# A change to a kernel

A Trainium2 kernel in Tile for eight cores. Each change is traced through the code before it is run; then its result is given, and at the end why.

## The inputs

From the reference program:

~~~python
D_MODEL = 2048
BATCH = 1
SEQ = 256
DEPTH = 1
RET_HEADS = 8
RET_DK = 128
RET_DV = 256
RET_CHUNK = 128
POOL_WINDOWS = (2, 4, 8, 16)
POOL_GROUPS = len(POOL_WINDOWS)
POOL_DIM = 1024
POOL_GDIM = POOL_DIM // POOL_GROUPS
N_BRANCH = 2
PEER_HEADS = 8
PEER_NKEYS = 128
PEER_N_EXPERTS = PEER_NKEYS * PEER_NKEYS
PEER_DKEY = 256
PEER_DHALF = PEER_DKEY // 2
PEER_TOPK = 16
PEER_BLOCK = 128
ROPE_BASE = 10000.0
EPS = 1e-6
Q_DIM = RET_HEADS * RET_DK
V_DIM = RET_HEADS * RET_DV
SPLITS = (Q_DIM, Q_DIM, V_DIM, V_DIM, POOL_DIM, N_BRANCH * D_MODEL)
IN_COLS = sum(SPLITS)
kernel_name = "hybrid_retention_pool_peer_block"
_drawn_inputs = setup_float32
def setup_float32(seed: int = 0) -> dict:
    key = jax.random.key(0)
    ks = jax.random.split(key, 16)
    f32 = jnp.float32
    nrm = lambda k, shape, scale: jax.random.normal(k, shape, f32) * scale
    return {
        "x": nrm(ks[0], (BATCH, SEQ, D_MODEL), 1.0),
        "norm1_w": 1.0 + nrm(ks[1], (DEPTH, D_MODEL), 0.02),
        "w_in": nrm(ks[2], (DEPTH, D_MODEL, IN_COLS), D_MODEL ** -0.5),
        "w_ret_o": nrm(ks[3], (DEPTH, V_DIM, D_MODEL), V_DIM ** -0.5),
        "w_pool_lin": nrm(ks[4], (DEPTH, POOL_GROUPS, POOL_GDIM, POOL_GDIM), POOL_GDIM ** -0.5),
        "pool_scale": 1.0 + nrm(ks[5], (DEPTH, POOL_DIM), 0.1),
        "w_pool_o": nrm(ks[6], (DEPTH, POOL_DIM, D_MODEL), POOL_DIM ** -0.5),
        "w_out": nrm(ks[7], (DEPTH, D_MODEL, D_MODEL), D_MODEL ** -0.5),
        "norm2_w": 1.0 + nrm(ks[8], (DEPTH, D_MODEL), 0.02),
        "peer_w_q": nrm(ks[9], (DEPTH, D_MODEL, PEER_HEADS * PEER_DKEY), D_MODEL ** -0.5),
        "peer_sub_keys": nrm(ks[10], (DEPTH, 2, PEER_NKEYS, PEER_DHALF), PEER_DHALF ** -0.5),
        "peer_u": nrm(ks[11], (DEPTH, PEER_N_EXPERTS, D_MODEL), D_MODEL ** -0.5),
        "peer_v": nrm(ks[12], (DEPTH, PEER_N_EXPERTS, D_MODEL), 0.5),
        "final_norm_w": 1.0 + nrm(ks[13], (D_MODEL,), 0.02),
    }
def setup_float32(seed=0):
    import zlib
    import numpy as np
    out = dict(_drawn_inputs(seed))
    spreads = {}
    factors = {}
    for name, (base, spread) in spreads.items():
        noise = np.random.default_rng([zlib.crc32(name.encode()), seed]).standard_normal(out[name].shape)
        drawn = base * np.exp(spread * noise) if base else spread * noise
        out[name] = __import__('jax').numpy.asarray(drawn.astype(out[name].dtype))
    for name, factor in factors.items():
        out[name] = (out[name] * factor).astype(out[name].dtype)
    return out
def setup_inputs():
    return {k: jnp.asarray(v).astype(jnp.bfloat16) for k, v in setup_float32(0).items()}
~~~

## The kernel

This version passes the check below. Lines that stand in the diff are not repeated here, as marked.

~~~python
import numpy as np
import ml_dtypes
from concourse import mybir
import concourse.bass as bass
bf = mybir.dt.bfloat16
f32 = mybir.dt.float32
u32 = mybir.dt.uint32
ACTF = mybir.ActivationFunctionType
OP = mybir.AluOpType
# ... lines 10 to 16 stand in the diff
        "w_pool_lin": (None, ("core_a", "core_b"), None, "hbm"),
        "pool_scale": (None, R8),
        "w_pool_o": (None, None, R8),
        "w_out": (None, None, R8),
        "norm2_w": (None, R8),
        "peer_w_q": (None, None, R8),
        "peer_u": (None, R8, None),
        "peer_v": (None, R8, None),
        "final_norm_w": (R8,),
    }
def _tables():
    b16 = ml_dtypes.bfloat16
    p = np.arange(128)
    half = 64
    inv = (10000.0 ** (-np.arange(half, dtype=np.float32) / half)).astype(np.float32)
    cosT = np.zeros((128, 2, 64), np.float32)
    sinT = np.zeros((128, 2, 64), np.float32)
    for tt in range(2):
        ang = (p + 128 * tt).astype(np.float32)[:, None] * inv[None]
        cosT[:, tt] = np.cos(ang)
        sinT[:, tt] = np.sin(ang)
    ident = np.eye(128, dtype=np.float32)
    sf = np.concatenate([cosT.reshape(128, -1), sinT.reshape(128, -1), ident], 1)
    iota128 = np.tile(np.arange(128, dtype=np.float32), (128, 1))
    iota16 = np.tile(np.arange(16, dtype=np.float32), (128, 1))
    sb = np.concatenate([ident, iota128, iota16, np.ones((128, 128), np.float32)], 1).astype(b16)
    cf = np.zeros((8, 128, 384 + 256), np.float32)
    cb = np.zeros((8, 128, 384 + 64), np.float32)
    t = np.arange(256)
    for c in range(8):
        lg = np.log(1.0 - 2.0 ** (-5.0 - c))
        d0 = t[None, :] - p[:, None]
        m0 = np.where(d0 >= 0, np.exp(lg * np.maximum(d0, 0)), 0.0)
        cf[c, :, 0:256] = m0 * 128.0 ** -0.5
        cf[c, :, 256:384] = m0[:, 0:128] * 128.0 ** -0.5
        w = 2 ** (c // 2 + 1)
        cnt = np.minimum(t + 1, w)
        cf[c, :, 384:640] = (1.0 / cnt)[None]
        band = np.zeros((256, 256))
        for tq in range(256):
            lo = max(0, tq - w + 1)
            band[lo:tq + 1, tq] = 1.0
            band[tq, tq] -= cnt[tq]
        cb[c, :, 0:256] = band[0:128]
        cb[c, :, 256:384] = band[128:256, 128:256]
        for j in range(32):
            tok = 32 * c + j
            cb[c, tok % 128, 384 + (tok // 128) * 32 + j] = 1.0
    return sf.astype(np.float32), sb, cf.astype(np.float32), cb.astype(b16)
def kernel(tc, ins, outs):
    nc = tc.nc
    SP, ACT, V, PL, PE = nc.sync, nc.scalar, nc.vector, nc.gpsimd, nc.tensor
    G8 = [list(range(8))]
    sfT, sbT, cfT, cbT = _tables()
    d_sf = nc.inline_tensor(sfT, name="c_sf")
    d_sb = nc.inline_tensor(sbT, name="c_sb")
    d_cf = nc.inline_tensor(cfT, name="c_cf")
    d_cb = nc.inline_tensor(cbT, name="c_cb")
    pid = SP.partition_id()
    pida = ACT.partition_id()
    x, w_in = ins["x"], ins["w_in"]
    with tc.sbuf_pool(name="sb", bufs=1) as sb, tc.psum_pool(name="ps", bufs=1) as ps:
        def T(shape, dt, name, tag=None, bufs=None):
            kw = {}
            if bufs is not None:
                kw["bufs"] = bufs
            return sb.tile(shape, dt, name=name, tag=tag or name, **kw)
        def PB(name):
            return ps.tile([128, 512], f32, name=name, tag="big", bufs=5)
        def PTR(name):
            return ps.tile([128, 1024], bf, name=name, tag="tr", bufs=3)
        xn = T([128, 2, 2048], bf, "xn", "s8", 4)
        xv = x[0].rearrange("(a p) d -> p a d", p=128)
        SP.dma_start(out=xn[:, :, 0:1024], in_=xv[:, :, 0:1024])
        SP.dma_start(out=xn[:, :, 1024:2048], in_=xv[:, :, 1024:2048])
        sbc = T([128, 400], bf, "sbc")
        ACT.dma_start(out=sbc[:], in_=d_sb.ap()[:, 0:400])
# ... lines 94 to 114 stand in the diff
        cbc = T([128, 448], bf, "cbc")
        ACT.dma_start(out=cbc[:], in_=d_cb.ap()[bass.ds(pida, 1)].rearrange("o p f -> p (o f)"))
# ... lines 117 to 124 stand in the diff
        xo = T([128, 2, 256], bf, "xo")
# ... lines 126 to 133 stand in the diff
        def ldw8(name, key):
# ... lines 135 to 159 stand in the diff
        iota16 = sbc[:, 256:272]
        onesb = sbc[:, 272:400]
# ... lines 162 to 167 stand in the diff
        PL.memset(mhalf[:], -0.5)
        econ = T([128, 32], f32, "econ")
        PL.memset(econ[:], float(np.e))
        poolr = T([128, 8, 256], bf, "poolr")
        retr = T([128, 8, 512], bf, "retr")
        mixr = T([128, 8, 512], bf, "mixr")
# ... lines 174 to 186 stand in the diff
            def send(dst, src, sem, **kw):
                return cc.remote_dma_broadcast_einops(dst, src, remote_sem=sem, **kw)
            pt = PTR("pt_v")
            PE.transpose(pt[:, 0:32], vst[:], identb[0:32, 0:32])
# ... lines 191 to 196 stand in the diff
                ptv = pt[:].rearrange("p (k t) -> p k t", k=4)
                for k in range(4):
                    for tt in range(2):
                        kk = kb * 4 + k
                        PE.transpose(ptv[:, k, tt * 128:(tt + 1) * 128], xn[:, tt, kk * 128:(kk + 1) * 128], identb)
                if kb % 2 == 0:
                    V.tensor_tensor(xT[:, kb * 4:kb * 4 + 4, :], ptv, w1T[:, kb * 4:kb * 4 + 4].unsqueeze(2).to_broadcast([128, 4, 256]), OP.mult)
                else:
# ... lines 205 to 219 stand in the diff
                    V.tensor_scalar(dg[:, tt * 128:(tt + 1) * 128], identf, r[:, tt:tt + 1], None, OP.mult)
                pb = PB(name + "p")
                PE.matmul(pb[:, 0:256], lhsT=onesf[:], rhs=dg[:], start=True, stop=True)
                o = T([128, 256], f32, name)
                ACT.copy(o[:], pb[:, 0:256])
                return o
            pA = [PB(f"pA{tt}") for tt in range(2)]
            for k in range(16):
                for tt in range(2):
                    PE.matmul(pA[tt][:], lhsT=xT[:, k, tt * 128:(tt + 1) * 128], rhs=wA[k // 4][:, k % 4, :], start=(k == 0), stop=(k == 15))
            RB1 = row_bcast(rs1, "RB1")
            qk = []
            vn = []
            for tt in range(2):
                qkt = T([128, 4, 64], f32, f"qk{tt}", "f1", 8)
                ACT.activation(qkt[:], pA[tt][:, 0:256].rearrange("p (a f) -> p a f", a=4), ACTF.Copy, scale=rs1[:, tt:tt + 1])
                vt = T([128, 256], bf, f"vn{tt}")
                ACT.activation(vt[:], pA[tt][:, 256:512], ACTF.Copy, scale=rs1[:, tt:tt + 1])
                qk.append(qkt)
                vn.append(vt)
            qkT = T([128, 2, 256], bf, "qkT", "f1", 8)
            pt = PTR("pt_qk")
            for tt in range(2):
                a_ = T([128, 4, 64], f32, f"ra{tt}", "f1", 8)
                b_ = T([128, 4, 64], f32, f"rb{tt}", "f1", 8)
                o_ = T([128, 2, 2, 64], bf, f"ro{tt}", "f1", 8)
                V.tensor_tensor(a_[:], qk[tt][:], cosT[:, tt:tt + 1, :].to_broadcast([128, 4, 64]), OP.mult)
                PL.tensor_tensor(b_[:], qk[tt][:], sinT[:, tt:tt + 1, :].to_broadcast([128, 4, 64]), OP.mult)
                av = a_[:].rearrange("p (q h) f -> p q h f", q=2)
                bv = b_[:].rearrange("p (q h) f -> p q h f", q=2)
                V.tensor_tensor(o_[:, :, 0, :], av[:, :, 0, :], bv[:, :, 1, :], OP.subtract)
                V.tensor_tensor(o_[:, :, 1, :], bv[:, :, 0, :], av[:, :, 1, :], OP.add)
                for q in range(2):
                    PE.transpose(pt[:, q * 256 + tt * 128:q * 256 + tt * 128 + 128], o_[:, q].rearrange("p h f -> p (h f)"), identb)
            V.tensor_copy(qkT[:], pt[:, 0:512].rearrange("p (q t) -> p q t", q=2))
            pS = PB("pS")
            PE.matmul(pS[:, 0:256], lhsT=qkT[:, 1, 0:128], rhs=qkT[:, 0, :], start=True, stop=True)
            PE.matmul(pS[:, 256:384], lhsT=qkT[:, 1, 128:256], rhs=qkT[:, 0, 128:256], start=True, stop=True)
            sT = T([128, 384], bf, "sT", "f1", 8)
            V.tensor_tensor(sT[:], pS[:, 0:384], cfc[:, 0:384], OP.mult)
            pR = PB("pR")
            PE.matmul(pR[:, 0:256], lhsT=sT[:, 0:128], rhs=vn[0][:], start=True, stop=True)
            PE.matmul(pR[:, 256:512], lhsT=sT[:, 128:256], rhs=vn[0][:], start=True, stop=False)
            PE.matmul(pR[:, 256:512], lhsT=sT[:, 256:384], rhs=vn[1][:], start=False, stop=True)
            pB_ = [PB(f"pB{tt}") for tt in range(2)]
            for k in range(16):
                for tt in range(2):
                    PE.matmul(pB_[tt][:], lhsT=xT[:, k, tt * 128:(tt + 1) * 128], rhs=wB[k // 4][:, k % 4, :], start=(k == 0), stop=(k == 15))
            bst = T([128, 2, 6], f32, "bst")
            mv = T([128, 2, 2], f32, "mv")
            gn = T([128, 2, 256], f32, "gn", "f2", 5)
            for tt in range(2):
                V.bn_stats(bst[:, tt, :], pR[:, tt * 256:(tt + 1) * 256])
                V.bn_aggr(mv[:, tt, :], bst[:, tt, :])
            grs = T([128, 2], f32, "grs")
            PL.tensor_scalar(grs[:], mv[:, :, 1], EPS, None, OP.add)
            PL.tensor_tensor(grs[:], grs[:], mhalf[:], OP.pow)
            for tt in range(2):
                V.tensor_scalar(gn[:, tt, :], pR[:, tt * 256:(tt + 1) * 256], mv[:, tt, 0:1], grs[:, tt:tt + 1], OP.subtract, OP.mult)
            pinn = T([128, 2, 256], bf, "pinn", "f1", 8)
            sg = T([128, 2, 256], f32, "sg", "f2", 5)
# ... lines 281 to 290 stand in the diff
                PE.matmul(pP[:, j * 256 + 128:j * 256 + 256], lhsT=pinn[:, 1, j * 128:(j + 1) * 128], rhs=cbc[:, 256:384], start=False, stop=True)
            pooled = T([128, 2, 256], bf, "pooled", "f1", 8)
            V.tensor_tensor(pooled[:], pP[:].rearrange("p (j t) -> p j t", j=2), cfc[:, 384:640].unsqueeze(1).to_broadcast([128, 2, 256]), OP.mult)
            pL = PB("pL")
# ... lines 295 to 301 stand in the diff
            for j in range(2):
                for tt in range(2):
                    PE.transpose(pt[:, j * 256 + tt * 128:j * 256 + tt * 128 + 128], retn[:, tt, j * 128:(j + 1) * 128], identb)
            V.tensor_copy(retT[:], pt[:, 0:512])
# ... lines 306 to 312 stand in the diff
                for j in range(2):
# ... lines 314 to 325 stand in the diff
            ACT.copy(xoT[:], pt[:, 0:512].rearrange("p (j t) -> p j t", j=2))
            ACT.copy(skT[:], pt[:, 512:768].rearrange("p (j t) -> p j t", j=2))
            pYP = PB("pYP")
            for j in range(2):
# ... lines 330 to 360 stand in the diff
            zT = T([128, 2, 256], bf, "zT", "f1", 8)
            sq = T([128, 2, 256], bf, "sq", "f1", 8)
# ... lines 363 to 373 stand in the diff
                    PE.matmul(pQ1[:, tt:tt + 1], lhsT=sq[:, j, tt * 128:(tt + 1) * 128], rhs=onesb[:, 0:1], start=(j == 0), stop=(j == 1))
            ssp = T([128, 2], f32, "ssp")
            V.tensor_copy(ssp[:], pQ1[:, 0:2])
            n3 += send(z2r[:], ssp[:], S[3], repeat=AG)
            cc.wait_inc(S[3], n3, acquire=[zr[:], z2r[:]])
            ss2 = T([128, 2], f32, "ss2")
            V.tensor_reduce(ss2[:], z2r[:].rearrange("p r t -> p t r"), AX.X, OP.add)
            rs2 = rstd_of(ss2[:], "rs2")
            x1n = T([128, 2, 256], f32, "x1n")
            pt1 = PB("pt1")
# ... lines 384 to 396 stand in the diff
            for tt in range(2):
                for a in range(2):
                    o = (tt * 2 + a) * 128
                    PE.matmul(psc[:, o:o + 128], lhsT=qT[:, a, tt * 128:(tt + 1) * 128], rhs=skT[:, a, :], start=True, stop=True)
            s_sb = T([128, 2, 2, 128], f32, "s_sb", "f2", 5)
            for tt in range(2):
                ACT.activation(s_sb[:, tt], psc[:, tt * 256:(tt + 1) * 256].rearrange("p (a k) -> p a k", a=2), ACTF.Copy, scale=rs2[:, tt:tt + 1])
            gA = T([128, 16, 256], bf, "gA", "s8", 4)
            def ustep(i2):
                pa = PB(f"pU{i2}")
# ... lines 407 to 413 stand in the diff
            vals = T([128, 2, 2, 16], f32, "vals")
            idx = T([128, 2, 2, 16], u32, "idx")
            msg = T([128, 2, 3, 16], bf, "msg")
            best = T([128, 2, 16], f32, "best")
            pos = T([128, 2, 16], u32, "pos")
            NEG = -3.0e38
            for tt in range(2):
                for a in range(2):
                    s2 = T([128, 128], f32, f"s2_{tt}{a}", "s2", 2)
                    V.max(vals[:, tt, a, 0:8], s_sb[:, tt, a, :])
                    V.max_index(idx[:, tt, a, 0:8], vals[:, tt, a, 0:8], s_sb[:, tt, a, :])
                    V.match_replace(s2[:], vals[:, tt, a, 0:8], s_sb[:, tt, a, :], NEG)
                    V.max(vals[:, tt, a, 8:16], s2[:])
                    V.max_index(idx[:, tt, a, 8:16], vals[:, tt, a, 8:16], s2[:])
                cand = T([128, 16, 16], f32, f"cand{tt}", "cand", 1)
                cand2 = T([128, 256], f32, f"cand2{tt}", "cand2", 1)
                V.tensor_tensor(cand[:], vals[:, tt, 0, :].unsqueeze(2).to_broadcast([128, 16, 16]), vals[:, tt, 1, :].unsqueeze(1).to_broadcast([128, 16, 16]), OP.add)
                cf_ = cand[:].rearrange("p a b -> p (a b)")
                V.max(best[:, tt, 0:8], cf_)
                V.max_index(pos[:, tt, 0:8], best[:, tt, 0:8], cf_)
                V.match_replace(cand2[:], best[:, tt, 0:8], cf_, NEG)
                V.max(best[:, tt, 8:16], cand2[:])
                V.max_index(pos[:, tt, 8:16], best[:, tt, 8:16], cand2[:])
            idxb = T([128, 2, 2, 16], bf, "idxb")
            V.tensor_copy(idxb[:], idx[:])
            pab = T([128, 2, 2, 16], u32, "pab")
            V.tensor_scalar(pab[:, :, 0, :], pos[:], 4, None, OP.logical_shift_right)
            V.tensor_scalar(pab[:, :, 1, :], pos[:], 15, None, OP.bitwise_and)
            pabb = T([128, 2, 2, 16], bf, "pabb")
            V.tensor_copy(pabb[:], pab[:])
            eq = T([128, 4, 16, 16], bf, "eq", "f2", 5)
            V.tensor_tensor(eq[:], pabb[:].rearrange("p t a k -> p (t a) k").unsqueeze(3).to_broadcast([128, 4, 16, 16]), iota16.unsqueeze(1).unsqueeze(1).to_broadcast([128, 4, 16, 16]), OP.is_equal)
            V.tensor_tensor(eq[:], eq[:], idxb[:].rearrange("p t a k -> p (t a) k").unsqueeze(2).to_broadcast([128, 4, 16, 16]), OP.mult)
            with nc.allow_low_precision("indices below 128 are exact in bf16"):
                V.tensor_reduce(msg[:, :, 0:2, :], eq[:].rearrange("p (t a) k c -> p t a k c", t=2), AX.X, OP.add)
            eg = T([128, 2, 16], f32, "eg")
            es = T([128, 2], f32, "es")
            V.tensor_tensor(eg[:], best[:], best[:, :, 0:1].to_broadcast([128, 2, 16]), OP.subtract)
            PL.tensor_tensor(eg[:], econ[:].rearrange("p (t k) -> p t k", t=2), eg[:], OP.pow)
            V.tensor_reduce(es[:], eg[:], AX.X, OP.add)
            er = T([128, 2], f32, "er")
            V.reciprocal(er[:], es[:])
            V.tensor_tensor(msg[:, :, 2, :], eg[:], er[:].unsqueeze(2).to_broadcast([128, 2, 16]), OP.mult)
            n4 = send(msgr[:], msg[:].rearrange("p t c k -> p (t c k)"), S[4], repeat=AG)
            cc.wait_inc(S[4], n4, acquire=[msgr[:]])
            for i in range(4, 8):
                utrans(i)
            for i2 in range(3):
                ustep(i2)
            for i in range(8, 12):
                utrans(i)
            psel = PB("psel")
            mvr = T([128, 6, 8, 16], bf, "mvr")
            V.tensor_copy(mvr[:], msgr[:].rearrange("p r (g k) -> p g r k", g=6))
            for c in range(3):
                for tt in range(2):
                    PE.matmul(psel[:, c * 32:(c + 1) * 32], lhsT=mvr[:, tt * 3 + c].rearrange("p r k -> p (r k)"), rhs=cbc[:, 384 + tt * 32:384 + tt * 32 + 32], start=(tt == 0), stop=(tt == 1))
            sel = T([128, 3, 32, 2], bf, "sel")
            V.tensor_copy(sel[:], psel[:, 0:96].rearrange("p (c t) -> p c t", c=3).unsqueeze(3).to_broadcast([128, 3, 32, 2]))
            OI = T([128, 32, 128], bf, "OI", "s8", 4)
            OJ = T([128, 32, 128], bf, "OJ", "s8", 4)
            def pairb(c, lo, n):
                return sel[:, c, lo:lo + n, :].unsqueeze(2).to_broadcast([128, n, 64, 2])
            def v4(t, lo, n):
                return t[:, lo:lo + n, :].rearrange("p t (a b) -> p t a b", b=2)
            iop = iota128.rearrange("p (a b) -> p a b", b=2).unsqueeze(1)
            gs = T([128, 8, 512], bf, "gs", "s8", 4)
            gsv = gs[:].rearrange("p s (i t) -> p (s i) t", i=16)
            for lo in range(0, 32, 8):
                n = 8
                V.tensor_tensor(v4(OI, lo, n), iop.to_broadcast([128, n, 64, 2]), pairb(0, lo, n), OP.is_equal)
                V.tensor_tensor(v4(OI, lo, n), v4(OI, lo, n), pairb(2, lo, n), OP.mult)
                V.tensor_tensor(v4(OJ, lo, n), iop.to_broadcast([128, n, 64, 2]), pairb(1, lo, n), OP.is_equal)
                for tb in range(lo, lo + n, 4):
                    pg = PB(f"pg{tb}")
                    for t in range(4):
                        PE.matmul(pg[:, t * 128:(t + 1) * 128], lhsT=OJ[:, tb + t, :], rhs=OI[:, tb + t, :], start=True, stop=True)
                    ACT.copy(gsv[:, :, tb:tb + 4].rearrange("p i t -> p t i"), pg[:].rearrange("p (t i) -> p t i", t=4))
            n5 = send(retr[:], gs[:], S[5], rearrange=A2A)
            cc.wait_inc(S[5], n5, acquire=[retr[:]])
            for i2 in range(3, 6):
                ustep(i2)
            for i in range(12, 16):
                utrans(i)
            for i2 in range(6, 8):
                ustep(i2)
            W = T([128, 16, 256], bf, "W", "s8", 4)
            Grv = retr[:].rearrange("p r (i t) -> p i r t", i=16)
            for ib in range(0, 16, 2):
                for i in range(ib, ib + 2):
                    V.tensor_tensor(W[:, i].rearrange("p (r t) -> p r t", r=8), gA[:, i].rearrange("p (r t) -> p r t", r=8), Grv[:, i], OP.mult)
# ... lines 505 to 566 stand in the diff
~~~

## The check

Each version is built for the chip and then run in the instruction-level simulator with its race detector on. The run must end, and the outputs must be finite and agree with the reference within bounds. A version can fail by a data race, a semaphore race, a deadlock, NaN or inf, wrong values, a read of memory that it has not written, or a refusal by the build. The simulator fills memory that was never written with NaN and refuses most reads of bytes that still belong to an earlier tile. Tile gives a tile its slot at its first write; tiles of one tag take their slots in the order in which the code first writes them, while other ready work may be reordered; a deadlock over slots is found when the kernel is built.

## Change 1, to the kernel above

~~~diff
--- before.py
+++ after.py
@@ -10,7 +10,7 @@
 AX = mybir.AxisListType
 R8 = ("core_a", "core_b", "hbm")
 EPS = 1e-6
-NS4 = 19
+NS4 = 22
 def input_shard_spec():
     return {
         "w_ret_o": (None, None, R8),
@@ -94,21 +94,30 @@
         vst = T([32, 128], bf, "vst")
         V.memset(vst[:], 0.0)
         ACT.dma_start(out=vst[0:16, :], in_=ins["norm1_w"][0].rearrange("(k p) -> k p", p=128))
-        ACT.dma_start(out=vst[16:18, :], in_=ins["norm2_w"][0].rearrange("(k p) -> k p", p=128))
-        ACT.dma_start(out=vst[18:19, :], in_=ins["pool_scale"][0].rearrange("(k p) -> k p", p=128))
+        n2b = T([128, 2], bf, "n2b")
+        ACT.dma_start(out=n2b[:], in_=ins["norm2_w"][0].rearrange("(p j) -> p j", j=2))
+        ACT.dma_start(out=vst[16:17, :], in_=ins["pool_scale"][0].rearrange("(k p) -> k p", p=128))
         sfc = T([128, 384], f32, "sfc")
         ACT.dma_start(out=sfc[:], in_=d_sf.ap())
+        chain = []
+        def bulk(insts, depth):
+            names = [i.ins.name for i in insts]
+            if len(chain) >= depth:
+                for b in insts:
+                    for n in chain[-depth]:
+                        tc.add_manual_dep(b.ins, n, mybir.DependencyInfo(mybir.DependencyClass.Sync, mybir.DependencyReason.DATA), reason="load depth")
+            chain.append(names)
         def W4(name):
             return T([128, 4, 512], bf, name, "s4", NS4)
         def ldw(dst, off, width, kq, nk):
             src = w_in[0, kq * 128:(kq + nk) * 128, bass.ds(off, width)]
-            SP.dma_start(out=dst, in_=src.rearrange("(k p) c -> p k c", p=128))
+            return SP.dma_start(out=dst, in_=src.rearrange("(k p) c -> p k c", p=128))
         wA, wB, wC = [], [], []
         for kq in range(0, 16, 4):
             t = W4(f"wA{kq}")
-            ldw(t[:, :, 0:128], pid * 128, 128, kq, 4)
-            ldw(t[:, :, 128:256], pid * 128 + 1024, 128, kq, 4)
-            ldw(t[:, :, 256:512], pid * 256 + 2048, 256, kq, 4)
+            bulk([ldw(t[:, :, 0:128], pid * 128, 128, kq, 4),
+                  ldw(t[:, :, 128:256], pid * 128 + 1024, 128, kq, 4),
+                  ldw(t[:, :, 256:512], pid * 256 + 2048, 256, kq, 4)], 4)
             wA.append(t)
         cfc = T([128, 640], f32, "cfc")
         ACT.dma_start(out=cfc[:], in_=d_cf.ap()[bass.ds(pida, 1)].rearrange("o p f -> p (o f)"))
@@ -117,8 +126,8 @@
         pgrp = pid // 2
         for kq in range(0, 16, 4):
             t = W4(f"wB{kq}")
-            ldw(t[:, :, 0:256], pid * 256 + 4096, 256, kq, 4)
-            ldw(t[:, :, 256:512], pgrp * 256 + 6144, 256, kq, 4)
+            bulk([ldw(t[:, :, 0:256], pid * 256 + 4096, 256, kq, 4),
+                  ldw(t[:, :, 256:512], pgrp * 256 + 6144, 256, kq, 4)], 4)
             wB.append(t)
         wlin = T([128, 2, 128], bf, "wlin")
         SP.dma_start(out=wlin[:], in_=ins["w_pool_lin"][0, 0].rearrange("(k p) c -> p k c", p=128))
@@ -126,8 +135,8 @@
         SP.dma_start(out=xo[:], in_=x[0, :, bass.ds(pid * 256, 256)].rearrange("(a p) d -> p a d", p=128))
         for kq in range(0, 16, 4):
             t = W4(f"wC{kq}")
-            ldw(t[:, :, 0:256], pid * 256 + 7168, 256, kq, 4)
-            ldw(t[:, :, 256:512], pid * 256 + 9216, 256, kq, 4)
+            bulk([ldw(t[:, :, 0:256], pid * 256 + 7168, 256, kq, 4),
+                  ldw(t[:, :, 256:512], pid * 256 + 9216, 256, kq, 4)], 3)
             wC.append(t)
         skn = T([128, 2, 128], bf, "skn")
         SP.dma_start(out=skn[:], in_=ins["peer_sub_keys"][0].rearrange("a k d -> k a d"))
@@ -135,25 +144,31 @@
             r = []
             for h in range(2):
                 t = T([128, 8, 256], bf, f"{name}{h}", "s4", NS4)
-                SP.dma_start(out=t[:], in_=ins[key][0, h * 1024:(h + 1) * 1024].rearrange("(k p) c -> p k c", p=128))
+                bulk([SP.dma_start(out=t[:], in_=ins[key][0, h * 1024:(h + 1) * 1024].rearrange("(k p) c -> p k c", p=128))], 3)
                 r.append(t)
             return r
         wpo = T([128, 8, 256], bf, "wpo", "s4", NS4)
-        SP.dma_start(out=wpo[:], in_=ins["w_pool_o"][0].rearrange("(k p) c -> p k c", p=128))
+        bulk([SP.dma_start(out=wpo[:], in_=ins["w_pool_o"][0].rearrange("(k p) c -> p k c", p=128))], 3)
         wro = ldw8("wro", "w_ret_o")
         wou = ldw8("wou", "w_out")
-        wqq = ldw8("wqq", "peer_w_q")
+        wqq = []
+        wqv = ins["peer_w_q"][0].rearrange("(r g i j) c -> r i g (j c)", r=8, g=8, j=2)
+        for h in range(2):
+            t = T([128, 4, 512], bf, f"wqq{h}", "s4", NS4)
+            bulk([SP.dma_start(out=t[16 * r:16 * r + 16], in_=wqv[r, :, h * 4:h * 4 + 4, :]) for r in range(8)], 3)
+            wqq.append(t)
         wf = T([128, 256], bf, "wf")
         SP.dma_start(out=wf[:], in_=ins["final_norm_w"][:].unsqueeze(0).to_broadcast([128, 256]))
         ur = []
         for i in range(16):
-            t = T([128, 2048], bf, f"ur{i}", "s4", NS4)
-            SP.dma_start(out=t[:], in_=ins["peer_u"][0, i * 128:(i + 1) * 128, :])
+            t = T([128, 4, 512], bf, f"ur{i}", "s4", NS4)
+            uv_ = ins["peer_u"][0, i * 128:(i + 1) * 128, :].rearrange("(m j) (a d) -> a j m d", m=4, a=4)
+            bulk([SP.dma_start(out=t[32 * a:32 * a + 32], in_=uv_[a]) for a in range(4)], 3)
             ur.append(t)
         vv = []
         for i in range(16):
             t = T([128, 2048], bf, f"vv{i}", "s4", NS4)
-            SP.dma_start(out=t[:], in_=ins["peer_v"][0, i * 128:(i + 1) * 128, :])
+            bulk([SP.dma_start(out=t[:], in_=ins["peer_v"][0, i * 128:(i + 1) * 128, :])], 3)
             vv.append(t)
         identb = sbc[:, 0:128]
         iota128 = sbc[:, 128:256]
@@ -162,6 +177,9 @@
         cosT = sfc[:, 0:128].rearrange("p (a f) -> p a f", a=2)
         sinT = sfc[:, 128:256].rearrange("p (a f) -> p a f", a=2)
         identf = sfc[:, 256:384]
+        warm = T([1, 2], f32, "warm")
+        PL.memset(warm[:], 0.0)
+        ACT.activation(warm[:, 1:2], warm[:, 0:1], ACTF.Gelu)
         onesf = T([128, 128], f32, "onesf")
         PL.memset(onesf[:], 1.0)
         mhalf = T([128, 2], f32, "mhalf")
@@ -174,13 +192,13 @@
         zr = T([128, 8, 512], bf, "zr")
         z2r = T([128, 8, 2], f32, "z2r")
         msgr = T([128, 8, 96], bf, "msgr")
-        yr2 = T([128, 2, 8, 128], bf, "yr2")
-        yr = [poolr[:].rearrange("p r f -> p (r f)").rearrange("p (q r f) -> p q r f", q=2, r=8)[:, q] for q in range(2)]
-        yr += [yr2[:, q] for q in range(2)]
-        xr = mixr[:].rearrange("p r f -> p (r f)").rearrange("p (q r f) -> p q r f", q=4, r=8)
-        sr = T([128, 8, 2], f32, "sr")
+        yr2 = T([128, 4, 8, 64], bf, "yr2")
+        xr = mixr[:].rearrange("p r f -> p (r f)")
+        xr0 = xr[:, 0:2048].rearrange("p (r f) -> p r f", r=8)
+        xr1 = xr[:, 2048:4096].rearrange("p (q r f) -> p q r f", q=4, r=8)
+        sr = T([128, 2, 8], f32, "sr")
         outsh = [poolr[:], retr[:], mixr[:], zr[:], z2r[:], msgr[:], yr2[:], sr[:]]
-        with tc.collective(replica_groups=G8, shared_outs=outsh, sems=8) as cc:
+        with tc.collective(replica_groups=G8, shared_outs=outsh, sems=16) as cc:
             S = cc.sems
             AG = "R p f -> S p R f"
             A2A = "R p S f -> S p R f"
@@ -191,6 +209,8 @@
             vT = T([128, 32], f32, "vT")
             V.tensor_copy(vT[:], pt[:, 0:32])
             w1T = vT[:, 0:16]
+            n2T = T([128, 2], f32, "n2T")
+            V.tensor_copy(n2T[:], n2b[:])
             xT = T([128, 16, 256], bf, "xT", "s8", 4)
             for kb in range(4):
                 pt = PTR(f"pt_x{kb}")
@@ -205,15 +225,17 @@
                     for k in range(4):
                         ACT.activation(xT[:, kb * 4 + k, :], ptv[:, k, :], ACTF.Copy, scale=w1T[:, kb * 4 + k:kb * 4 + k + 1])
             ss1 = T([128, 2], f32, "ss1")
-            junk = T([128, 2048], bf, "junk", "uT", 4)
+            junk = T([128, 2048], bf, "junk", "s4", NS4)
             for tt in range(2):
                 ACT.activation(junk[:], xn[:, tt, :], ACTF.Square, accum_out=ss1[:, tt:tt + 1])
             def rstd_of(ss, name):
                 r = T([128, ss.shape[1]], f32, name)
                 PL.tensor_scalar(r[:], ss, 1.0 / 2048, EPS, OP.mult, OP.add)
-                PL.tensor_tensor(r[:], r[:], mhalf[:], OP.pow)
+                PL.tensor_tensor(r[:], r[:], mhalf[:, 0:ss.shape[1]], OP.pow)
                 return r
             rs1 = rstd_of(ss1[:], "rs1")
+            hs1 = T([128, 2], f32, "hs1")
+            PL.tensor_scalar(hs1[:], rs1[:], 0.5, None, OP.mult)
             def row_bcast(r, name):
                 dg = T([128, 256], f32, name + "d", "rbd", 1)
                 for tt in range(2):
@@ -281,10 +303,10 @@
             gr = T([128, 2, 256], f32, "gr", "f2", 5)
             for tt in range(2):
                 ACT.activation(pinn[:, tt, :], pB_[tt][:, 256:512], ACTF.Copy, scale=rs1[:, tt:tt + 1])
-                ACT.activation(sg[:, tt, :], pB_[tt][:, 0:256], ACTF.Sigmoid, scale=rs1[:, tt:tt + 1])
-                V.scalar_tensor_tensor(gr[:, tt, :], pB_[tt][:, 0:256], rs1[:, tt:tt + 1], gn[:, tt, :], OP.mult, OP.mult)
+                ACT.activation(sg[:, tt, :], pB_[tt][:, 0:256], ACTF.Tanh, scale=hs1[:, tt:tt + 1])
+                V.scalar_tensor_tensor(gr[:, tt, :], pB_[tt][:, 0:256], hs1[:, tt:tt + 1], gn[:, tt, :], OP.mult, OP.mult)
             retn = T([128, 2, 256], bf, "retn", "f1", 8)
-            V.tensor_tensor(retn[:], gr[:], sg[:], OP.mult)
+            V.scalar_tensor_tensor(retn[:], sg[:], 1.0, gr[:], OP.add, OP.mult)
             pP = PB("pP")
             for j in range(2):
                 PE.matmul(pP[:, j * 256:j * 256 + 256], lhsT=pinn[:, 0, j * 128:(j + 1) * 128], rhs=cbc[:, 0:256], start=True, stop=False)
@@ -295,7 +317,7 @@
             for j in range(2):
                 PE.matmul(pL[:, 0:256], lhsT=wlin[:, j, :], rhs=pooled[:, j, :], start=(j == 0), stop=(j == 1))
             pls = T([128, 256], bf, "pls", "f1", 8)
-            ACT.activation(pls[:], pL[:, 0:256], ACTF.Copy, scale=vT[:, 18:19])
+            ACT.activation(pls[:], pL[:, 0:256], ACTF.Copy, scale=vT[:, 16:17])
             n0 = send(poolr[:], pls[:], S[0], repeat=AG)
             retT = T([128, 512], bf, "retT", "f1", 8)
             pt = PTR("pt_ret")
@@ -306,7 +328,7 @@
             n1 = send(retr[:], retT[:], S[1], repeat=AG)
             cc.wait_inc(S[0], n0, acquire=[poolr[:]])
             cc.wait_inc(S[1], n1, acquire=[retr[:]])
-            gts = T([128, 4, 256], f32, "gts", "uT", 4)
+            gts = T([128, 4, 256], f32, "gts", "s4", NS4)
             gsig = gts
             for half in range(2):
                 pC = PB(f"pC{half}")
@@ -314,12 +336,12 @@
                     for k in range(16):
                         PE.matmul(pC[:, j * 256:(j + 1) * 256], lhsT=wC[k // 4][:, k % 4, half * 256 + j * 128:half * 256 + j * 128 + 128], rhs=xT[:, k, :], start=(k == 0), stop=(k == 15))
                 V.tensor_tensor(gts[:, half * 2:half * 2 + 2, :], pC[:].rearrange("p (j t) -> p j t", j=2), RB1[:].unsqueeze(1).to_broadcast([128, 2, 256]), OP.mult)
-                ACT.activation(gsig[:, half * 2:half * 2 + 2, :], gts[:, half * 2:half * 2 + 2, :], ACTF.Sigmoid)
+                ACT.activation(gsig[:, half * 2:half * 2 + 2, :], gts[:, half * 2:half * 2 + 2, :], ACTF.Tanh, scale=0.5)
             xoT = T([128, 2, 256], bf, "xoT")
             pt = PTR("pt_xo")
             for j in range(2):
                 for tt in range(2):
-                    PE.transpose(pt[:, j * 256 + tt * 128:j * 256 + tt * 128 + 128], xo[:, tt, j * 128:(j + 1) * 128], identb)
+                    PE.transpose(pt[:, j * 256 + tt * 128:j * 256 + tt * 128 + 128], xo[:, tt, :].rearrange("p (c s) -> p s c", s=2)[:, j, :], identb)
             skT = T([128, 2, 128], f32, "skT")
             for a in range(2):
                 PE.transpose(pt[:, 512 + a * 128:640 + a * 128], skn[:, a, :], identb)
@@ -330,31 +352,24 @@
                 for k in range(8):
                     PE.matmul(pYP[:, j * 256:(j + 1) * 256], lhsT=wpo[:, k, j * 128:(j + 1) * 128], rhs=poolr[:, k, :], start=(k == 0), stop=(k == 7))
             mp = T([128, 2, 256], f32, "mp", "f2", 5)
-            V.tensor_tensor(mp[:], pYP[:].rearrange("p (j t) -> p j t", j=2), gsig[:, 2:4, :], OP.mult)
+            V.scalar_tensor_tensor(mp[:], gsig[:, 2:4, :], 1.0, pYP[:].rearrange("p (j t) -> p j t", j=2), OP.add, OP.mult)
             mixT = T([128, 512], bf, "mixT", "f1", 8)
             m1 = T([128, 2, 256], f32, "m1", "f2", 5)
             pYR = [PB(f"pYR{j}") for j in range(2)]
             for j in range(2):
                 for k in range(16):
                     PE.matmul(pYR[j][:, 0:256], lhsT=wro[k // 8][:, k % 8, j * 128:(j + 1) * 128], rhs=retr[:, k // 2, (k % 2) * 256:(k % 2) * 256 + 256], start=(k == 0), stop=(k == 15))
-                V.tensor_tensor(m1[:, j, :], pYR[j][:, 0:256], gsig[:, j, :], OP.mult)
+                V.scalar_tensor_tensor(m1[:, j, :], gsig[:, j, :], 1.0, pYR[j][:, 0:256], OP.add, OP.mult)
                 V.tensor_tensor(mixT[:, j * 256:(j + 1) * 256], m1[:, j, :], mp[:, j, :], OP.add)
             n2 = send(mixr[:], mixT[:], S[2], repeat=AG)
             cc.wait_inc(S[2], n2, acquire=[mixr[:]])
             uT = [None] * 16
             def utrans(i):
-                t = T([128, 16, 128], bf, f"uT{i}", "uT", 4)
-                for hh in range(2):
-                    pt = PTR(f"pt_u{i}_{hh}")
-                    for k in range(8):
-                        kk = hh * 8 + k
-                        PE.transpose(pt[:, k * 128:(k + 1) * 128], ur[i][:, kk * 128:(kk + 1) * 128], identb)
-                    dst = t[:, hh * 8:hh * 8 + 8, :].rearrange("p k e -> p (k e)")
-                    if hh == 0:
-                        V.tensor_copy(dst, pt[:])
-                    else:
-                        ACT.copy(dst, pt[:])
-                uT[i] = t
+                t = T([128, 8, 4, 32], f32, f"uT{i}", "s4", NS4)
+                src = ur[i][:].bitcast(f32).rearrange("p m (h f i) -> p m f h i", h=2, f=8)
+                for m in range(4):
+                    V.transpose(t[:, :, m, :], src[:, m])
+                uT[i] = t[:].rearrange("p f m j -> p (f m j)").bitcast(bf).rearrange("p (f e s) -> p f s e", f=8, s=2)
             for i in range(4):
                 utrans(i)
             x1T = T([128, 2, 256], f32, "x1T")
@@ -363,11 +378,11 @@
             for j in range(2):
                 pX = PB(f"pX{j}")
                 for k in range(16):
-                    PE.matmul(pX[:, 0:256], lhsT=wou[k // 8][:, k % 8, j * 128:(j + 1) * 128], rhs=mixr[:, k // 2, (k % 2) * 256:(k % 2) * 256 + 256], start=(k == 0), stop=(k == 15))
-                V.tensor_tensor(x1T[:, j, :], pX[:, 0:256], xoT[:, j, :], OP.add)
-                V.tensor_scalar(zT[:, j, :], x1T[:, j, :], vT[:, 16 + j:17 + j], None, OP.mult)
+                    PE.matmul(pX[:, 0:256], lhsT=wou[k // 8][:, k % 8, :].rearrange("p (c s) -> p s c", s=2)[:, j, :], rhs=mixr[:, k // 2, (k % 2) * 256:(k % 2) * 256 + 256], start=(k == 0), stop=(k == 15))
+                V.scalar_tensor_tensor(x1T[:, j, :], pX[:, 0:256], 0.5, xoT[:, j, :], OP.mult, OP.add)
+                V.tensor_scalar(zT[:, j, :], x1T[:, j, :], n2T[:, j:j + 1], None, OP.mult)
                 ACT.activation(sq[:, j, :], x1T[:, j, :], ACTF.Square)
-            n3 = send(zr[:], zT[:].rearrange("p j t -> p (j t)"), S[3], repeat=AG)
+            n3 = send(zr[:].rearrange("p r f -> p (r f)"), zT[:].rearrange("p j t -> p (j t)"), S[3], repeat="R (g i) f -> S (R i) (g f)", sizes={"g": 8})
             pQ1 = PB("pSS")
             for tt in range(2):
                 for j in range(2):
@@ -384,13 +399,13 @@
             for tt in range(2):
                 for j in range(2):
                     PE.transpose(pt1[:, tt * 256 + j * 128:tt * 256 + j * 128 + 128], x1T[:, j, tt * 128:(tt + 1) * 128], identf)
-            ACT.copy(x1n[:], pt1[:].rearrange("p (a d) -> p a d", a=2))
+            ACT.copy(x1n[:].rearrange("p a (c s) -> p a s c", s=2), pt1[:].rearrange("p (a s c) -> p a s c", a=2, s=2))
             zk = lambda k: zr[:, k // 2, (k % 2) * 256:(k % 2) * 256 + 256]
             qT = T([128, 2, 256], f32, "qT", "f2", 5)
             for a in range(2):
                 pq = PB(f"pq{a}")
                 for k in range(16):
-                    PE.matmul(pq[:, 0:256], lhsT=wqq[k // 8][:, k % 8, a * 128:(a + 1) * 128], rhs=zk(k), start=(k == 0), stop=(k == 15))
+                    PE.matmul(pq[:, 0:256], lhsT=wqq[k // 8][:, (k // 2) % 4, (k % 2) * 256 + a * 128:(k % 2) * 256 + a * 128 + 128], rhs=zk(k), start=(k == 0), stop=(k == 15))
                 ACT.copy(qT[:, a, :], pq[:, 0:256])
             RB2 = row_bcast(rs2, "RB2")
             psc = PB("psc")
@@ -407,7 +422,7 @@
                 for h in range(2):
                     i = i2 * 2 + h
                     for k in range(16):
-                        PE.matmul(pa[:, h * 256:(h + 1) * 256], lhsT=uT[i][:, k, :], rhs=zk(k), start=(k == 0), stop=(k == 15))
+                        PE.matmul(pa[:, h * 256:(h + 1) * 256], lhsT=uT[i][:, k // 2, k % 2, :], rhs=zk(k), start=(k == 0), stop=(k == 15))
                 a1 = T([128, 2, 256], f32, f"a1_{i2}", "f2", 5)
                 V.tensor_tensor(a1[:], pa[:].rearrange("p (h t) -> p h t", h=2), RB2[:].unsqueeze(1).to_broadcast([128, 2, 256]), OP.mult)
                 ACT.activation(gA[:, i2 * 2:i2 * 2 + 2, :], a1[:], ACTF.Gelu)
@@ -505,62 +520,71 @@
             def vmm(pY, tt, q, i):
                 rv = vv[i][:].rearrange("p (r q c) -> p r q c", r=8, q=4)[:, :, q, :]
                 PE.matmul(pY[:].rearrange("p (r c) -> p r c", r=8), lhsT=W[:, i, tt * 128:(tt + 1) * 128], rhs=rv, start=(i == 0), stop=(i == 15))
-            ysall = T([128, 4, 8, 2, 64], bf, "ysall", "s8", 4)
-            ys = [ysall[:, q] for q in range(4)]
-            ny = 0
-            def evac(pY, tt, q):
-                src = pY[:].rearrange("p (r c) -> p r c", r=8)
+            ys0 = T([128, 8, 256], bf, "ys0", "s4", NS4)
+            ys1 = T([128, 4, 8, 64], bf, "ys1", "s4", NS4)
+            x2 = T([128, 2, 256], f32, "x2")
+            xw = T([128, 2, 256], bf, "xw")
+            ssq = T([128, 2, 4], f32, "ssq")
+            sso = T([128, 2], f32, "sso")
+            ot = T([128, 2, 2048], bf, "ot", "s8", 4)
+            ov = outs[0][0].rearrange("(a p) d -> p a d", p=128)
+            def reduce_part(src, tt, lo, n, slot):
+                ysum = T([128, 256], f32, f"ysum{tt}{lo}", "ysum", 2)
+                V.tensor_reduce(ysum[:, 0:n], src, AX.X, OP.add)
+                V.tensor_tensor(x2[:, tt, lo:lo + n], ysum[:, 0:n], x1n[:, tt, lo:lo + n], OP.add)
+                V.tensor_tensor(xw[:, tt, lo:lo + n], x2[:, tt, lo:lo + n], wf[:, lo:lo + n], OP.mult)
+                j = T([128, 256], bf, f"sqj{tt}{lo}", "sqj", 2)
+                ACT.activation(j[:, 0:n], x2[:, tt, lo:lo + n], ACTF.Square, accum_out=ssq[:, tt, slot:slot + 1])
+            def final(tt):
+                ss3 = T([128, 1], f32, f"ss3{tt}")
+                V.tensor_reduce(ss3[:], sr[:, tt, :], AX.X, OP.add)
+                rs3 = rstd_of(ss3[:], f"rs3{tt}")
                 if tt == 0:
-                    V.tensor_copy(ys[q][:, :, tt, :], src)
+                    V.tensor_scalar(ot[:, 0, :], xr[:, 0:2048], rs3[:, 0:1], None, OP.mult)
+                    SP.dma_start(out=ov[:, 0, :], in_=ot[:, 0, :])
                 else:
-                    ACT.copy(ys[q][:, :, tt, :], src)
-            x2 = T([128, 4, 2, 64], f32, "x2")
-            xw = T([128, 4, 2, 64], bf, "xw")
-            sqj = T([128, 2, 64], bf, "sqj", "sqj", 2)
-            ssq = T([128, 2, 4], f32, "ssq")
-            def ysend(q, sem):
-                return send(yr[q], ys[q].rearrange("p s t c -> p s (t c)"), sem, rearrange=A2A)
-            def yred(q):
-                ysum = T([128, 128], f32, f"ysum{q}", "ysum", 2)
-                V.tensor_reduce(ysum[:], yr[q].rearrange("p r f -> p f r"), AX.X, OP.add)
-                V.tensor_tensor(x2[:, q], ysum[:].rearrange("p (t c) -> p t c", t=2), x1n[:, :, q * 64:(q + 1) * 64], OP.add)
-                for tt in range(2):
-                    j = T([128, 64], bf, f"sqj{q}{tt}", "sqj", 2)
-                    ACT.activation(j[:], x2[:, q, tt, :], ACTF.Square, accum_out=ssq[:, tt, q:q + 1])
-                V.tensor_tensor(xw[:, q], x2[:, q], wf[:, q * 64:(q + 1) * 64].unsqueeze(1).to_broadcast([128, 2, 64]), OP.mult)
-                return send(xr[:, q], xw[:, q].rearrange("p t c -> p (t c)"), S[7], repeat=AG)
+                    for h in range(2):
+                        dst = ot[:, 1, :].rearrange("p (r q c) -> p q r c", r=8, q=4)[:, :, h * 4:h * 4 + 4, :]
+                        if h == 0:
+                            V.tensor_scalar(dst, xr1[:, :, h * 4:h * 4 + 4, :], rs3[:, 0:1], None, OP.mult)
+                        else:
+                            for q in range(4):
+                                ACT.activation(dst[:, q], xr1[:, q, h * 4:h * 4 + 4, :], ACTF.Copy, scale=rs3[:, 0:1])
+                        SP.dma_start(out=ov[:, 1, h * 1024:(h + 1) * 1024], in_=ot[:, 1, h * 1024:(h + 1) * 1024])
             p4 = [PB(f"pY{n}") for n in range(4)]
             for i in range(16):
-                for q in range(2):
-                    for tt in range(2):
-                        vmm(p4[q * 2 + tt], tt, q, i)
-            nA = 0
-            for q in range(2):
-                for tt in range(2):
-                    evac(p4[q * 2 + tt], tt, q)
-                nA += ysend(q, S[6])
-            for q in range(2, 4):
-                for tt in range(2):
-                    pY = PB(f"pY{q}{tt}")
-                    for i in range(16):
-                        vmm(pY, tt, q, i)
-                    evac(pY, tt, q)
-                nA += ysend(q, S[6])
-            cc.wait_inc(S[6], nA, acquire=[poolr[:], yr2[:]])
-            nx = 0
+                for q in range(4):
+                    vmm(p4[q], 0, q, i)
             for q in range(4):
-                nx += yred(q)
-            sso = T([128, 2], f32, "sso")
-            V.tensor_reduce(sso[:], ssq[:], AX.X, OP.add)
-            nx += send(sr[:], sso[:], S[7], repeat=AG)
-            cc.wait_inc(S[7], nx, acquire=[mixr[:], sr[:]])
-        ss3 = T([128, 2], f32, "ss3")
-        V.tensor_reduce(ss3[:], sr[:].rearrange("p r t -> p t r"), AX.X, OP.add)
-        rs3 = rstd_of(ss3[:], "rs3")
-        ot = T([128, 2, 2048], bf, "ot", "s8", 4)
-        ov = outs[0][0].rearrange("(a p) d -> p a d", p=128)
-        xrv = xr.rearrange("p q r (t c) -> p t r q c", t=2)
-        for tt in range(2):
-            dst = ot[:, tt, :].rearrange("p (r q c) -> p r q c", r=8, q=4)
-            V.tensor_scalar(dst, xrv[:, tt], rs3[:, tt:tt + 1], None, OP.mult)
-            SP.dma_start(out=ov[:, tt, :], in_=ot[:, tt, :])
+                (V.tensor_copy if q % 2 else ACT.copy)(ys0[:, :, q * 64:(q + 1) * 64], p4[q][:].rearrange("p (r c) -> p r c", r=8))
+            n6 = send(poolr[:], ys0[:], S[6], rearrange=A2A)
+            cc.wait_inc(S[6], n6, acquire=[poolr[:]])
+            def vq(q):
+                pY = PB(f"pY1{q}")
+                for i in range(16):
+                    vmm(pY, 1, q, i)
+                pv = pY[:].rearrange("p (r c) -> p r c", r=8)
+                ACT.copy(ys1[:, q, 0:4], pv[:, 0:4])
+                V.tensor_copy(ys1[:, q, 4:8], pv[:, 4:8])
+                n = send(yr2[:, q], ys1[:, q], S[8 + q], rearrange=A2A)
+                cc.wait_inc(S[8 + q], n, acquire=[yr2[:, q]])
+            def r1(q):
+                reduce_part(yr2[:, q].rearrange("p r f -> p f r"), 1, q * 64, 64, q)
+                return send(xr1[:, q], xw[:, 1, q * 64:(q + 1) * 64], S[7], repeat=AG)
+            vq(0)
+            reduce_part(poolr[:].rearrange("p r f -> p f r"), 0, 0, 256, 0)
+            n12 = send(xr0, xw[:, 0, :], S[12], repeat=AG)
+            n12 += send(sr[:, 0, :].unsqueeze(2), ssq[:, 0, 0:1], S[12], repeat=AG)
+            cc.wait_inc(S[12], n12, acquire=[xr0, sr[:, 0, :]])
+            vq(1)
+            nx = r1(0)
+            final(0)
+            vq(2)
+            nx += r1(1)
+            vq(3)
+            nx += r1(2)
+            nx += r1(3)
+            V.tensor_reduce(sso[:, 1:2], ssq[:, 1, :], AX.X, OP.add)
+            nx += send(sr[:, 1, :].unsqueeze(2), sso[:, 1:2], S[7], repeat=AG)
+            cc.wait_inc(S[7], nx, acquire=[xr[:, 2048:4096], sr[:, 1, :]])
+            final(1)
~~~

### Trace

1. The hunks in order.
- `NS4` goes from 19 to 22 (tag `s4`).
- `norm2_w` moves from `vst` to `n2b`; `pool_scale` moves to row 16 of `vst`.
- `bulk` adds manual dependencies between loads at depth 4 or 3.
- `wqq` and `ur` get new shapes and are loaded in 8 and 4 pieces.
- `warm` runs a Gelu. `yr2`, `xr0`, `xr1` and `sr` are new views or shapes; sems go from 8 to 16.
- `n2T` is new. `junk` moves from tag `uT` to `s4`. `rstd_of` slices `mhalf`; `hs1` is new.
- Sigmoid becomes Tanh with halved scale in the gates; `pls` scales by `vT[:, 16:17]`.
- `gts` moves to `s4`. `xoT`, `wou`, `x1n` use the even/odd column split; `x1T` takes 0.5.
- `utrans` becomes four VectorE transposes into an fp32 tile of tag `s4`, with no PSUM.
- `zr` is sent with a new partition pattern; `wqq` and `uT` are indexed to match.
- The tail is rewritten: `ys0`, `ys1` in `s4`, sends on S[6], S[7], S[8..11], S[12].

2. Space. Each `s4` slot is 4 KiB per partition (4·512·2, 8·256·2 or 2048·2 bytes). Three more slots add 12 KiB. Tag `uT` had four 4 KiB slots, and all its users (`junk`, `gts`, `uT{i}`) moved, so 16 KiB goes. The old `ysall` leaves `s8`, which keeps its 4 slots. Growth elsewhere is small (`n2b`, `hs1`, wider `xw`-like tiles), so the sum does not grow noticeably.

3. `vst`. Rows 0 to 15 hold `norm1_w`, row 16 `pool_scale`, the rest zeros from the memset. The transpose gives `vT[:, 0:16]` and `vT[:, 16]`, which `pls` reads. `n2T` is copied from `n2b`, where partition p holds elements 2p and 2p+1. `zT[:, j]` uses `n2T[:, j]`, and `wou` and `xoT` use columns 2c+j. These agree.

4. Gate arithmetic. sigmoid(v) = 0.5(1+tanh(v/2)). `sg` is tanh(pB·rs1/2) and `gr` carries `hs1`, so `retn = (sg+1)·gr` is exact. For `gsig`, `(gsig+1)·pYP` and `(gsig+1)·pYR` are doubled, and `x1T` multiplies by 0.5. These agree. Each `scalar_tensor_tensor` there has one PSUM tensor input only, which the Trainium skill allows.

5. `bulk`. Can a manual dependency close a cycle by itself? With depth 4, group 4 (`wB0`) waits on group 0 (`wA0`); with depth 3, `wC0` (group 8) waits on group 5. Every edge points backwards to a load, so the edges alone are acyclic.

6. `utrans` layout. `ur[i]` is 512 bf16 by 4, so 256 fp32 words per m; h=2, f=8, i=16 gives 256. For each m, `src[:, m]` has 8·2·16 = 256 words and the target `t[:, :, m, :]` 8·32 = 256, in 32x32 blocks. A word carries a bf16 pair, so the s index becomes j of `d = 2c+s`. The k indexing `uT[i][:, k // 2, k % 2, :]` and `zk(k)` with k//2 as the slab and k%2 as j follow the same split. The source is 4-D against a 3-D destination; nothing printed decides how the builder treats that.

7. Now the order in tag `s4`. The question: can every tile of that tag get its slot? First writes in code order:
- 0 to 3 `wA`, 4 to 7 `wB`, 8 to 11 `wC`
- 12 `wpo`, 13 and 14 `wro`, 15 and 16 `wou`, 17 and 18 `wqq`
- 19 to 34 `ur0` to `ur15`
- 35 to 50 `vv0` to `vv15`
- 51 `junk`, then `gts`, then `uT0` to `uT15`, then `ys0`, `ys1`.
The loads stand at the top of the kernel, and `junk = T([128, 2048], bf, "junk", "s4", NS4)` is written after them by `ACT.activation(junk[:], xn[:, tt, :], ACTF.Square, accum_out=ss1[...])`. Tiles of one tag are first written in code order, so `junk` waits until `vv15` has its slot.

8. By hand with 22 slots: indices 0 to 21 (through `ur2`) take slots at once. Index 22 (`ur3`) needs one release, and index 51 needs 30 releases. What can be released before `junk` is written? `wA` needs only `PE.matmul(pA[tt][:], ...)`, which needs `xT` and no statistic. That is 4 releases, letting `ur3` to `ur6` in.

9. The next release is `wB`, through `pB_`. PSUM tag `big` has 5 buffers; the order of first writes is `pA0`, `pA1`, `RB1p`, `pS`, `pR`, `pB0`. `RB1p` is written by a matmul on `dg`, which is made from `rs1`: `V.tensor_scalar(dg[...], identf, r[:, tt:tt + 1], ...)`. `rs1 = rstd_of(ss1[:], "rs1")`, and `ss1` is the accumulator output of the activation that writes `junk`. The same holds for `qkt`, which reads `pA` with `scale=rs1`. So `pB0` cannot be written before `junk`, and `wB` is not released. `wC`, `wpo`, `wro`, `wou`, `wqq` are read later still in the same `big` order.

10. Could the 4 `wA` releases suffice? 22+4 = 26 slots granted, through index 25 (`ur6`). `junk` is index 51. The wait is a circle: `junk` waits behind `ur7`; `ur7` waits for `wB0`; `wB0` waits for `pB`; `pB` waits for `RB1p`; `RB1p` waits for `rs1`, hence `junk`.

11. Before the change, `junk` had tag `uT` with 4 slots and met no queue of loads, so `rs1` was free. A second circle has the same source: `vv15` (index 50) needs 29 releases, of which the 19 weights give 19 and the rest must be `ur` tiles. A `ur` tile is released by `V.transpose` into `uT{i}`, whose slot in `s4` comes after `vv15`. This one stands even without `junk`.

12. The tail, briefly. S[8+q] carries one increment each for q = 0 to 3, S[12] sums the `xr0` and `sr[:, 0]` sends, S[7] the four `r1` sends and the last `sr`. With sems=16 the highest index is 12. `xr0` and `xr1` reuse `mixr`, whose readers (`pX`) precede `zr` and all later exchanges. No certain fault shows there.

13. Weighing. The arithmetic and semaphore changes close on the printed lines; the rank difference in `V.transpose` stays undecided. The slot circle in `s4` holds on every schedule, because both the tag order and the `big` order are fixed. The expectation is that the build reports the slot deadlock.

Verdict before the run: it deadlocks (chance of passing: 7 in 100).

### Result

The version deadlocked.

~~~text
concourse.bass_interp.DeadlockException: Deadlock detected!
Tile ur7_232 (needed by I-233, InstDMACopy from kernel.py::166) is waiting for a slot of tag 's4' of pool 'sb' (bufs=22); all of that tag's slots are held by ur0_197, ur1_202, ur2_207, ur3_212, ur4_217, ur5_222, ur6_227, wB0_137, wB12_146, wB4_140, wB8_143, wC0_153, wC12_162, wC4_156, wC8_159, wou0_173, wou1_175, wpo_167, wqq0_177, wqq1_186, wro0_169, wro1_171.
If the tiles on a line above must be live at the same time, raise bufs= for their tag or give some of them another tag.
Core 0, ins I-238, InstDMACopy from kernel.py::166 deadlocked waiting for instruction I-233, InstDMACopy from kernel.py::166 to start in instruction I-238
Core 0, ins I-239, InstDMACopy from kernel.py::166 deadlocked waiting for instruction I-233, InstDMACopy from kernel.py::166 to start in instruction I-239
Core 0, ins I-248, InstDMACopy from kernel.py::166 deadlocked waiting for instruction I-236, InstDMACopy from kernels/tile_ow
~~~

## Trying a fix

Steps 7 to 11 found it: `ur7_232`, load I-233, waits while seven `ur` and fifteen weight tiles hold all 22 `s4` slots. Step 10's `junk` and step 11's `uT` circles both need cutting, so these and `gts` return to tag `uT`.

~~~diff
--- before.py
+++ after.py
@@ -11,5 +11,5 @@
 R8 = ("core_a", "core_b", "hbm")
 EPS = 1e-6
-NS4 = 22
+NS4 = 18
 def input_shard_spec():
     return {
@@ -226,5 +226,5 @@
                         ACT.activation(xT[:, kb * 4 + k, :], ptv[:, k, :], ACTF.Copy, scale=w1T[:, kb * 4 + k:kb * 4 + k + 1])
             ss1 = T([128, 2], f32, "ss1")
-            junk = T([128, 2048], bf, "junk", "s4", NS4)
+            junk = T([128, 2048], bf, "junk", "uT", 4)
             for tt in range(2):
                 ACT.activation(junk[:], xn[:, tt, :], ACTF.Square, accum_out=ss1[:, tt:tt + 1])
@@ -329,5 +329,5 @@
             cc.wait_inc(S[0], n0, acquire=[poolr[:]])
             cc.wait_inc(S[1], n1, acquire=[retr[:]])
-            gts = T([128, 4, 256], f32, "gts", "s4", NS4)
+            gts = T([128, 4, 256], f32, "gts", "uT", 4)
             gsig = gts
             for half in range(2):
@@ -366,5 +366,5 @@
             uT = [None] * 16
             def utrans(i):
-                t = T([128, 8, 4, 32], f32, f"uT{i}", "s4", NS4)
+                t = T([128, 8, 4, 32], f32, f"uT{i}", "uT", 4)
                 src = ur[i][:].bitcast(f32).rearrange("p m (h f i) -> p m f h i", h=2, f=8)
                 for m in range(4):
~~~

`junk`, `gts` and `uT` no longer queue behind `vv15`, so weights and `ur` tiles drain. Eighteen `s4` slots plus four `uT` slots keep the change's 88 KiB. Eighteen is exact in the tail: sixteen `vv` tiles live with `ys0` and `ys1`, after all 35 earlier tiles are released. The main risk is a fault that the deadlock hid, in the fp32 block transposes, the `zr` partition pattern or the manual dependencies. Chance of passing: 80 in 100.

The patched version passed the check.

The run confirms that the slot circles are gone and the outputs agree; the patched version was not run on a chip. The patch cures the fault for the check. It gives up the move of `junk`, `gts` and the `uT` tiles into `s4` and the three added slots, leaving one fewer than the old 19, so `wqq1` now waits for a `wA` slot. The `gts` hunk and `NS4 = 18` were not tested alone.

## Why change 1 failed

A tag hands out slots in the order in which the code first writes its tiles, as the check states, so no tile may stand behind loads that wait for slots which only that tile's readers or results free. Before the change `ur` and `vv` also stood in `s4`, but `junk`, `gts` and the `uT` tiles had tag `uT` with 4 slots, which protected them. Another `NS4` near 19 alone is no cure.

On a chip. The build stops while the instructions are being ordered, so no program exists and nothing reaches a chip.

The trace in hindsight. Steps 7 to 10 decided it, and the message bears them out.

Step 11: "the 19 weights give 19" is false. `wou` needs `mixr`, hence `mp`, hence `gts`, which stands in `s4` after `vv15`; `wqq` comes later still. Without `junk`, at most 15 weights come free before `gts`. The second circle still stands, and `gts` closes one of its own; the patched version has neither.

Step 2: "wider `xw`-like tiles" is false: `xw` holds 512 elements before and after; `ysum` and the `sqj` tiles grew.

Step 4: "has one PSUM tensor input only" is false of `retn`, whose `scalar_tensor_tensor` reads `sg` and `gr`, both in SBUF; at most one holds for all of them.

Step 12: "one increment each" is false: it is one send each, and every one of the eight senders adds 2 to a receiver's semaphore, so a send counts for at least 16.

The doubt of step 6 over the `V.transpose` shapes is settled: the patched version changes only the tag in `utrans`, and it passed.

To carry over. When a change moves a tile into a tag shared with prefetched loads, list that tag's first writes in code order and check that no tile queued behind the loads is needed to release the slots those loads wait for.
